# A change to a kernel

A Trainium2 kernel in raw Bass. Each change is traced through the code before it is run; then its result is given, and at the end why.

## The inputs

From the reference program:

~~~python
D_MODEL = 1024
BATCH = 1
SEQ = 2048
DEPTH = 1
DEC_BATCH = 8
DEC_SEQ = 8
PAST_LEN = 4096
PAGE_SIZE = 128
MIX_WIDTH = D_MODEL
ATT_HEADS = 8
ATT_KV_HEADS = 2
ATT_HEAD_DIM = 64
ATT_GROUP = ATT_HEADS // ATT_KV_HEADS
WINDOW = 128
ATT_BLOCK = WINDOW
ATT_SCALE = ATT_HEAD_DIM ** -0.5
ML_HEADS = 4
ML_V_DIM = 128
ML_QK_DIM = 64
ML_CHUNK = 64
ML_SCALE = ML_QK_DIM ** -0.5
D_FF = 2816
CONV_W = 3
EPS = 1e-6
ATT_Q_W = ATT_HEADS * ATT_HEAD_DIM
ATT_KV_W = ATT_KV_HEADS * ATT_HEAD_DIM
ML_QK_W = ML_HEADS * ML_QK_DIM
ML_V_W = ML_HEADS * ML_V_DIM
IN_WIDTH = ATT_Q_W + 2 * ATT_KV_W + 2 * ML_QK_W + 2 * ML_V_W + 2 * ML_HEADS
kernel_name = "hymba_swa_sink_mlstm_convffn_step"
_drawn_inputs = setup_inputs
def setup_inputs(seed: int = 0) -> dict:
    key = jax.random.key(seed)
    ks = jax.random.split(key, 24)
    f32 = jnp.float32
    nrm = lambda k, shape, s: jax.random.normal(k, shape, f32) * s
    b_gates = jnp.concatenate([
        nrm(ks[11], (DEPTH, ML_HEADS), 0.1),
        3.0 + nrm(ks[12], (DEPTH, ML_HEADS), 0.5)], axis=-1)
    return {
        "x_prompt": nrm(ks[0], (BATCH, SEQ, D_MODEL), 1.0),
        "x_sample": nrm(ks[1], (DEC_BATCH, DEC_SEQ, D_MODEL), 1.0),
        "cache_attn_k": nrm(ks[2], (DEPTH, DEC_BATCH, WINDOW, ATT_KV_HEADS, ATT_HEAD_DIM), 1.0),
        "cache_attn_v": nrm(ks[3], (DEPTH, DEC_BATCH, WINDOW, ATT_KV_HEADS, ATT_HEAD_DIM), 1.0),
        "state_mlstm_C": nrm(ks[4], (DEPTH, DEC_BATCH, ML_HEADS, ML_V_DIM, ML_QK_DIM), 0.1),
        "state_mlstm_n": nrm(ks[5], (DEPTH, DEC_BATCH, ML_HEADS, ML_QK_DIM), 0.1),
        "state_mlstm_m": nrm(ks[6], (DEPTH, DEC_BATCH, ML_HEADS), 1.0),
        "cache_ffn_conv": nrm(ks[7], (DEPTH, DEC_BATCH, CONV_W - 1, D_FF), 1.0),
        "norm_mix_w": 1.0 + nrm(ks[8], (DEPTH, D_MODEL), 0.02),
        "w_in": nrm(ks[9], (DEPTH, D_MODEL, IN_WIDTH), D_MODEL ** -0.5),
        "b_gates": b_gates,
        "q_norm_w": 1.0 + nrm(ks[13], (DEPTH, ATT_HEAD_DIM), 0.02),
        "k_norm_w": 1.0 + nrm(ks[14], (DEPTH, ATT_HEAD_DIM), 0.02),
        "sinks": nrm(ks[15], (DEPTH, ATT_HEADS), 0.5),
        "ml_norm_w": 1.0 + nrm(ks[16], (DEPTH, ML_V_W), 0.02),
        "w_out": nrm(ks[17], (DEPTH, MIX_WIDTH, D_MODEL), MIX_WIDTH ** -0.5),
        "norm_ffn_w": 1.0 + nrm(ks[18], (DEPTH, D_MODEL), 0.02),
        "w_ffn_in": nrm(ks[19], (DEPTH, D_MODEL, 2 * D_FF), D_MODEL ** -0.5),
        "conv_w": nrm(ks[20], (DEPTH, CONV_W, D_FF), CONV_W ** -0.5),
        "conv_b": nrm(ks[21], (DEPTH, D_FF), 0.02),
        "w_down": nrm(ks[22], (DEPTH, D_FF, D_MODEL), D_FF ** -0.5),
    }
def setup_inputs(seed=0):
    import zlib
    import numpy as np
    out = dict(_drawn_inputs(seed))
    spreads = {}
    factors = {'q_norm_w': 8.0,
     'k_norm_w': 2.9,
     'sinks': 64.0,
     'ml_norm_w': 6.984,
     'norm_ffn_w': 2.904,
     'conv_b': 5.636}
    for name, (base, spread) in spreads.items():
        noise = np.random.default_rng([zlib.crc32(name.encode()), seed]).standard_normal(out[name].shape)
        drawn = base * np.exp(spread * noise) if base else spread * noise
        out[name] = __import__('jax').numpy.asarray(drawn.astype(out[name].dtype))
    for name, factor in factors.items():
        out[name] = (out[name] * factor).astype(out[name].dtype)
    return out
~~~

## The kernel

This version passes the check below. Parts that the changes do not touch are left out, as marked.

~~~python
from contextlib import ExitStack
import concourse.bass as bass
from concourse import mybir
F32 = mybir.dt.float32
F32R = mybir.dt.float32r
ALU = mybir.AluOpType
ACT = mybir.ActivationFunctionType
AX = mybir.AxisListType.X
P = 128
D = 1024
KC = D // P
SEQ = 2048
NT = SEQ // P
SB, ST = 8, 8
NS = SB * ST
HQ, HKV, HD = 8, 2, 64
GQ = HQ // HKV
WIN = 128
MH, MQK, MV = 4, 64, 128
# ... lines 20 to 27 left out
ATT_W = HQ * HD + 2 * HKV * HD
QW = HQ * HD
KVW = HKV * HD
MLQ = MH * MQK
# ... lines 32 to 37 stand in the diff
    @property
    def n(self):
        return 2 * self.i + self.c
    @property
    def h(self):
        return self.i + self.c // 2
    def __add__(self, k):
        return Tile(self.i, self.c + k)
    def __sub__(self, k):
        return Tile(self.i, self.c - k)
def wait(eng, sem, value):
    if isinstance(value, int) and value <= 0:
        return
    eng.wait_ge(sem, value)
class Steps:
    def __init__(self, sem, per=1):
        self.sem, self.per = sem, per
    def mark(self, ins):
        ins.then_inc(self.sem, 1)
    def wait(self, eng, tile, step=None):
        step = self.per - 1 if step is None else step
        wait(eng, self.sem, self.per * tile.n + step + 1)
class Landed:
    def __init__(self, sems, per=1):
        self.sems, self.per = sems, per
    def mark(self, dma, tile):
        dma.then_inc(self.sems[tile.p], 16)
    def wait(self, eng, tile):
        wait(eng, self.sems[tile.p], 16 * self.per * (tile.h + 1))
def mm3(nc, out, a_hi, a_lo, b_hi, b_lo, first, last):
    nc.tensor.matmul(out, a_hi, b_hi, start=first, stop=False)
    nc.tensor.matmul(out, a_hi, b_lo, start=False, stop=False)
    return nc.tensor.matmul(out, a_lo, b_hi, start=False, stop=last)
class Stage:
    def __init__(self, nc, ctx, tag):
        self.nc, self.ctx, self.tag, self.sems = nc, ctx, tag, []
        ctx.callback(self.clear)
# ... lines 75 to 77 left out
    def sb(self, name, shape, dt=F32):
        return self.ctx.enter_context(self.nc.sbuf_tensor(f"{self.tag}_{name}", shape, dt))
    def twin(self, name, shape):
        at = (self.nc.sbuf_base + 31) // 32 * 32
        raw = self.sb(f"{name}_raw", shape)
        return raw, self.nc.alloc_sbuf_tensor_at(f"{self.tag}_{name}_lo", shape, F32R, offset=at)
    def sem(self, name):
        self.sems.append(self.nc.alloc_semaphore(name=f"{self.tag}_{name}"))
        return self.sems[-1]
    def steps(self, name, per=1):
        return Steps(self.sem(name), per)
    def landed(self, name, per=1):
        return Landed([self.sem(f"{name}0"), self.sem(f"{name}1")], per)
    def banks(self):
        return [self.ctx.enter_context(self.nc.psum_tensor(f"{self.tag}_bank{b}", [P, 512], F32)) for b in range(8)]
def tiles_loop(eng, step, first, last, peel=14):
# ... lines 94 to 100 left out
class Weight:
    def __init__(self, keep, name, width):
        self.width = width
        at = (keep.nc.sbuf_base + 31) // 32 * 32
        self.offset = at
        raw = keep.sb(f"{name}_raw", [P, KC * width])
        self.raw = raw[:, :].rearrange("p (c n) -> p c n", c=KC)
        self.lo_buf = keep.nc.alloc_sbuf_tensor_at(f"{keep.tag}_{name}_lo", [P, KC * width], F32R, offset=at)
        self.lo = self.lo_buf[:, :].rearrange("p (c n) -> p c n", c=KC)
        self.landed = [keep.sem(f"{name}_landed{n}") for n in range(KC // 2)]
    def load(self, sp, columns):
        self.loads = 2 * 16 * len(columns)
        for c in range(KC):
            at = 0
            for src in columns:
                n = src.shape[-1]
                sp.dma_start(self.raw[:, c, at:at + n], src[c * P:(c + 1) * P, :]).then_inc(self.landed[c // 2], 16)
                at += n
    def use(self, k, name):
        self.hi_buf = k.sb(f"{name}_hi", [P, KC * self.width], F32R)
        self.hi = self.hi_buf[:, :].rearrange("p (c n) -> p c n", c=KC)
        self.rounded, self.split = k.sem(f"{name}_rounded"), k.sem(f"{name}_split")
    def use_over(self, k, offset):
        self.hi_buf = k.nc.alloc_sbuf_tensor_at(f"{k.tag}_next_hi", [P, KC * self.width], F32R, offset=offset)
        self.hi = self.hi_buf[:, :].rearrange("p (c n) -> p c n", c=KC)
        self.hi_offset = offset
        self.rounded, self.split = k.sem("next_rounded"), k.sem("next_split")
    def round(self, nc, act, chunks=range(KC)):
        for c in chunks:
            act.wait_ge(self.landed[c // 2], self.loads)
            nc.scalar.activation(self.hi[:, c, :], self.raw[:, c, :], ACT.Copy).then_inc(self.rounded, 1)
    def subtract(self, nc, dve, chunks=range(KC)):
        for c in chunks:
# ... lines 134 to 139 stand in the diff
        built, landed = k.sem("built"), k.sem("landed")
        block = ctx.enter_context(nc.Block())
        @block.sync
        def _(sp):
# ... lines 144 to 150 left out
            ):
                sp.dma_start(dst[:, :], src).then_inc(landed, 16)
# ... lines 153 to 162 left out
        def _(pool):
# ... lines 164 to 188 left out
            select(C["sel_j"][:, :].rearrange("k (a j t) -> k a j t", j=GQ, t=ST), [[0, P // 32], [-1, GQ], [0, ST]], 0, 1, 1.0)
            select(C["mask_s8"][:, :], [[1, WIN + ST]], 0, -1, NEG, op=ALU.is_gt)
            select(C["mask_s8"][:, :], [[-1, WIN + ST]], WIN, 1, NEG, op=ALU.is_ge)
# ... lines 192 to 208 stand in the diff
        xvar = k.sb("xvar", [P, 1])
        xr = k.sb("xr", [P, 1])
        qss = k.sb("qss", [P, HQ + HKV])
        qvar = k.sb("qvar", [P, HQ + HKV])
        qr = k.sb("qr", [P, HQ + HKV])
        qu = k.sb("qu", [P, QW + KVW])
        qn = k.sb("qn", [P, QW])
        kn = k.sb("kn", [P, KVW])
# ... lines 217 to 232 left out
        ckT = k.sb("ckT", [P, SB, WIN + ST])
        vnew = k.sb("vnew", [ST, SB, KVW])
        qTs = k.sb("qTs", [P, SB, GQ * ST])
        mask_s = k.sb("mask_s", [P, WIN + ST])
        sink_s = k.sb("sink_s", [P, HKV])
        ss = k.sb("ss", [P, 4, WIN + ST])
# ... lines 239 to 245 stand in the diff
        x_square = k.steps("x_square")
        x_var = k.steps("x_var")
# ... lines 248 to 252 left out
        h_out = k.landed("h_out", 2)
        proj = k.steps("proj", 2)
        z_ready = k.steps("z_ready", 2)
# ... lines 256 to 260 left out
        qk_normed = k.steps("qk_normed", 2)
        v_kept = k.steps("v_kept")
        qk_turned = k.steps("qk_turned", 2)
        q_kept = k.steps("q_kept")
        k_kept = k.steps("k_kept")
# ... lines 266 to 274 left out
        o_ready = k.steps("o_ready")
        o_out = k.landed("o_out")
        k_out, v_out = k.sem("k_out"), k.sem("v_out")
        def rows(t):
            return NS if t.c == NT else P
        samp = Tile(0, NT)
# ... lines 281 to 292 stand in the diff
            def load_x(t):
                x_normed.wait(sp, t - 2)
                if t.c == NT:
                    x_in.mark(sp.dma_start(x[0:NS, t.p, :], ins["x_sample"].rearrange("b t d -> (b t) d")), t)
# ... lines 297 to 308 left out
            def store_o(t):
                o_ready.wait(sp, t)
# ... lines 311 to 313 left out
            sp.dma_start(ck[:, :, :], ins["cache_attn_k"][0].rearrange("b s k d -> s b (k d)")).then_inc(s_in, 16)
            sp.dma_start(cv[:, :, :], ins["cache_attn_v"][0].rearrange("b s k d -> s b (k d)")).then_inc(s_in, 16)
            for b_ in range(SB):
                for cache, out in ((ins["cache_attn_k"], outs["k_sample"]), (ins["cache_attn_v"], outs["v_sample"])):
                    sp.dma_start(out[0, b_, 0:WIN - ST].rearrange("s k d -> s (k d)"),
                                 cache[0, b_, ST:WIN].rearrange("s k d -> s (k d)")).then_inc(s_out, 16)
            store_h(Tile(0, 0))
            load_ahead(sp)
            def period(t):
                load_x(t + 2) if not (isinstance(t.c, int) and isinstance(t.i, int) and t.c + 2 > NT) else None
                store_h(t + 1)
# ... lines 325 to 330 stand in the diff
            v_kept.wait(sp, last)
            sp.dma_start(outs["v_prompt"][0, 0].rearrange("s k d -> s (k d)"), v[:, last.p, :]).then_inc(v_out, 16)
            z_ready.wait(sp, samp)
            vs = z[0:NS, samp.p, QW + KVW:ATT_W]
            for b_ in range(SB):
                rows_b = z[b_ * ST:(b_ + 1) * ST, samp.p, QW + KVW:ATT_W]
                sp.dma_start(vnew[:, b_, :], rows_b).then_inc(s_vnew, 16)
                sp.dma_start(outs["v_sample"][0, b_, WIN - ST:WIN].rearrange("s k d -> s (k d)"), rows_b).then_inc(s_out, 16)
# ... lines 339 to 348 stand in the diff
            h_out.wait(sp, samp - 1)
            o_out.wait(sp, last)
            o_out.wait(sp, last - 1)
        @block.tensor
        def _(pe):
            def turn_h(t):
                r = rows(t)
                x_normed.wait(pe, t)
                for b in range(2):
                    if b == 0:
                        q_kept.wait(pe, t - 2)
                    elif not (isinstance(t.i, int) and t.c < 2):
                        z_ready.wait(pe, t - 1, 0)
# ... lines 362 to 366 left out
            def project(t, g):
                r = rows(t)
                lo, hi = ((0, QW), (QW, ATT_W))[g]
                if g == 0:
                    h_split.wait(pe, t)
                z_ready.wait(pe, t - 1, g)
                for c in range(KC):
                    if isinstance(t.i, int) and t.c == 0 and g == 0:
                        pe.wait_ge(w.split, c + 1)
                    a = slice(c * P, c * P + r)
                    ins_ = mm3(nc, bank[g][0:r, 0:hi - lo], h_hi[:, t.p, a], h_lo[:, t.p, a],
                               w.hi[:, c, lo:hi], w.lo[:, c, lo:hi], c == 0, c == KC - 1)
                proj.mark(ins_)
            def turn_p(t, first=False):
                for b in range(4):
                    s_exp.wait(pe, t, b // 2)
                    for hh in range(2):
                        h = 2 * b + hh
                        for part in ((1,) if first else (0, 1)):
                            at = hh * 256 + part * P
                            ins_ = nc.tensor.transpose(bank[4 + b][:, at:at + P],
                                                       s[:, h * 256 + part * P:h * 256 + (part + 1) * P], C["ident"][:, :])
                    p_turned.mark(ins_)
# ... lines 390 to 394 left out
                    ins_ = nc.tensor.transpose(bank[2][:, j * P:j * P + r], qn[0:r, j * P:(j + 1) * P], C["ident"][0:r, 0:r])
                qk_turned.mark(ins_)
                o_ready.wait(pe, t - 2)
                qk_turned.mark(nc.tensor.transpose(bank[3][:, 0:r], kn[0:r, :], C["ident"][0:r, 0:r]))
            def values(t, first=False):
# ... lines 400 to 403 left out
                for h in range(HQ):
                    kv = h // GQ
# ... lines 406 to 433 left out
            def period(t):
                static = isinstance(t.i, int)
# ... lines 436 to 442 left out
                if not (static and t.c == 0):
                    values(t - 1, first=static and t.c == 1)
# ... lines 445 to 468 stand in the diff
                part = slice(kv * HD, (kv + 1) * HD)
                for b4 in range(4):
# ... lines 471 to 482 stand in the diff
            for g in range(4):
                kv, bq = g // 2, g % 2
                for b4 in range(4):
                    b_ = bq * 4 + b4
                    out = bank[3][b4 * 32:(b4 + 1) * 32, g * HD:(g + 1) * HD]
                    nc.tensor.matmul(out, psT[:, g, b4 * 32:(b4 + 1) * 32], cv[:, b_, kv * HD:(kv + 1) * HD], start=True, stop=False)
# ... lines 489 to 494 stand in the diff
                r = rows(t)
                x_in.wait(act, t)
# ... lines 497 to 499 left out
            def round_h(t):
                r = rows(t)
                h_out.wait(act, t - 2)
                proj.wait(act, t - 2)
# ... lines 504 to 508 left out
            def keep_z(t, g):
                r = rows(t)
                lo, hi = ((0, QW), (QW, ATT_W))[g]
                proj.wait(act, t, g)
                if g == 0:
                    z_scaled.wait(act, t - 2)
                else:
                    v_kept.wait(act, t - 2)
                z_ready.mark(nc.scalar.activation(z[0:r, t.p, lo:hi], bank[g][0:r, 0:hi - lo], ACT.Copy))
# ... lines 518 to 532 left out
            def keep_p(t, first=False):
                for b in range(2):
                    p_turned.wait(act, t, b)
                    pv.wait(act, t - 1)
                    parts = slice(1, 2) if first else slice(0, 2)
                    dst = pT[:, b * 512:(b + 1) * 512].rearrange("p (h a r) -> p h a r", h=2, a=2)[:, :, parts, :]
                    src = bank[4 + b][:, :].rearrange("p (h a r) -> p h a r", h=2, a=2)[:, :, parts, :]
                    p_kept_a.mark(nc.scalar.activation(dst, src, ACT.Copy))
# ... lines 541 to 547 left out
            def period(t):
                static = isinstance(t.i, int)
                ahead = not (static and t.c + 2 > NT)
# ... lines 551 to 559 left out
                else:
                    next_w.round(nc, act, range(3))
# ... lines 562 to 581 stand in the diff
                r = rows(t)
                x_square.wait(dve, t)
# ... lines 584 to 591 left out
            def split_h(t):
                r = rows(t)
                for b in range(2):
                    h_rounded.wait(dve, t, b)
                    src = h_bank[b][:, :].rearrange("p (c r) -> p c r", c=4)[:, :, 0:r]
                    hi = h_hi[:, t.p, b * 512:(b + 1) * 512].rearrange("p (c r) -> p c r", c=4)[:, :, 0:r]
# ... lines 598 to 619 left out
            def keep_p(t, first=False):
                for b in range(2, 4):
                    p_turned.wait(dve, t, b)
                    pv.wait(dve, t - 1)
                    parts = slice(1, 2) if first else slice(0, 2)
                    dst = pT[:, b * 512:(b + 1) * 512].rearrange("p (h a r) -> p h a r", h=2, a=2)[:, :, parts, :]
                    src = bank[4 + b][:, :].rearrange("p (h a r) -> p h a r", h=2, a=2)[:, :, parts, :]
                    p_kept_v.mark(nc.vector.tensor_copy(dst, src))
# ... lines 628 to 658 left out
            def denominators(t):
                s_exp.wait(dve, t)
# ... lines 661 to 666 stand in the diff
                norm_x(Tile(0, t0))
            split_h(Tile(0, 0))
# ... lines 669 to 673 left out
            def period(t):
                static = isinstance(t.i, int)
                ahead = not (static and t.c + 2 > NT)
# ... lines 677 to 681 left out
                if not (static and t.c == 0):
                    keep_p(t - 1, first=static and t.c == 1)
                if ahead:
                    split_h(t + 2)
# ... lines 686 to 711 stand in the diff
                src = bank[4 + g // 2][:, (g % 2) * 256:(g % 2) * 256 + WIN + ST]
# ... lines 713 to 715 left out
            nc.vector.reduce_max(stat[:, 0, :], ss[:, :, :], axis=AX).then_inc(s_dve, 1)
            dve.wait_ge(s_dve, 2)
            sink_g = sink_s[:, :].unsqueeze(2).broadcast_to([P, HKV, 2])
            four = lambda a: a.rearrange("p (k b) -> p k b", k=HKV)
            nc.vector.tensor_tensor(four(stat[:, 1, :]), four(stat[:, 0, :]), sink_g, ALU.max).then_inc(s_dve, 1)
# ... lines 721 to 736 stand in the diff
                                    stat[:, 7, :].unsqueeze(2).broadcast_to([P, 4, HD]), ALU.mult).then_inc(s_os, 1)
        @block.gpsimd
        def _(pool):
# ... lines 740 to 744 left out
            def keep_v(t):
                r = rows(t)
                z_ready.wait(pool, t, 1)
                pv.wait(pool, t - 1)
                v_kept.mark(nc.gpsimd.tensor_tensor(v[0:r, t.p, :], z[0:r, t.p, QW + KVW:ATT_W], C["ones"][0:r, 0:KVW], ALU.mult))
            def square_z(t):
                r = rows(t)
                z_ready.wait(pool, t, 1)
# ... lines 753 to 760 left out
            def weigh_qk(t):
                r = rows(t)
                z_scaled.wait(pool, t)
                qk_turned.wait(pool, t - 1)
                qk_normed.mark(nc.gpsimd.tensor_tensor(
                    qn[0:r, :].rearrange("p (j k d) -> p k j d", k=HKV, d=HD),
# ... lines 767 to 773 stand in the diff
            square_z(Tile(0, 0))
            rstd_z(Tile(0, 0))
            weigh_qk(Tile(0, 0))
            def period(t):
                static = isinstance(t.i, int)
                if not (static and t.c + 2 > NT):
                    rstd_x(t + 2)
                square_z(t + 1)
                rstd_z(t + 1)
# ... lines 783 to 802 stand in the diff
        ig = k.sb("ig", [MH, P])
        fg = k.sb("fg", [MH, P])
        nab = k.sb("nab", [MH, P])
# ... lines 806 to 828 left out
        h1 = k.sb("h1", [P, MLV])
        eo = k.sb("eo", [P, MLV])
# ... lines 831 to 839 stand in the diff
        rows_a = k.steps("rows_a", 5)
        mid = k.steps("mid", 3)
# ... lines 842 to 860 left out
        o_ready = k.steps("o_ready")
# ... lines 862 to 866 left out
        samp = Tile(0, NT)
        last = Tile(0, NT - 1)
# ... lines 869 to 888 left out
        def need(eng, name, n=1):
            eng.wait_ge(ev[name], n)
        block = ctx.enter_context(nc.Block())
        @block.sync
        def _(sp):
            def load_h(t):
                proj.wait(sp, t - 2)
                dst = hh[:, t.p, :, :].bitcast(F32)
                if t.c == NT:
                    cut = lambda x_: x_.rearrange("p a (c r) -> p (a c) r", r=P)[:, :, 0:NS]
                    h_in.mark(sp.dma_start(cut(dst), cut(h_dram[NT])), t)
                else:
                    h_in.mark(sp.dma_start(dst, h_dram[bass.ds(t.n, 1)].rearrange("a p b n -> (a p) b n")), t)
            def store_o(t):
# ... lines 903 to 914 stand in the diff
                if not (isinstance(t.i, int) and t.c < 1):
                    store_o(t - 1)
# ... lines 917 to 920 left out
            for j in range(2):
                for hd in range(2):
                    sp.dma_start(outs["C_prompt"][0, 0, 2 * j + hd], Cp[:, j * P + hd * MQK:j * P + (hd + 1) * MQK]).then_inc(prompt_out, 16)
# ... lines 924 to 926 left out
            with nc.allow_non_contiguous_dma(reason="four stabilisers"):
                sp.dma_start(outs["m_prompt"][0, 0, :].rearrange("(h a) -> h a", a=1), m[:, last.p, P - 1:P]).then_inc(prompt_out, 16)
# ... lines 929 to 933 left out
            sp.dma_start(outs["n_sample"][0].rearrange("b h d -> b (h d)"), nn[:, :]).then_inc(ev["out"], 16)
            for hd in range(MH):
                need(sp, "Cn", hd + 1)
                sp.dma_start(outs["C_sample"][0, :, hd].rearrange("b v d -> v b d"), Cn[:, hd]).then_inc(ev["out"], 16)
            need(sp, "joined")
            o_ready.wait(sp, samp)
# ... lines 940 to 945 stand in the diff
        def _(pe):
            def project(t, g):
                r = rows(t)
                if g == 0:
                    h_in.wait(pe, t)
                z_ready.wait(pe, t - 1 if g < 2 else t, (g - 2) % G)
                for c in range(KC):
                    at = slice(c * P, c * P + r)
                    ins_ = mm3(nc, bank[g % 2][0:r, 0:GW], hh[:, t.p, 0, at], hh[:, t.p, 1, at],
                               w.hi[:, c, g * GW:(g + 1) * GW], w.lo[:, c, g * GW:(g + 1) * GW], c == 0, c == KC - 1)
                proj.mark(ins_)
            def turn(t):
                r = rows(t)
                z_ready.wait(pe, t, 1)
                joined.wait(pe, t - 1)
                for n in range(4):
                    ins_ = nc.tensor.transpose(bank[2][:, n * P:n * P + r], z[0:r, t.p, QM + n * P:QM + (n + 1) * P], C["ident"][0:r, 0:r])
                turned.mark(ins_)
                for n in range(2):
                    ins_ = nc.tensor.transpose(bank[3][0:MH, n * P:n * P + r], z[0:r, t.p, n * MH:(n + 1) * MH], C["ident"][0:r, 0:r])
# ... lines 966 to 984 left out
                    ins_ = nc.tensor.transpose(bank[7][:, n * MH:(n + 1) * MH], R[:, n, :], C["ident"][0:MH, 0:MH])
                mid.mark(ins_)
            def sums(t):
# ... lines 988 to 1000 left out
                capped.wait(pe, t)
                for j in range(2):
# ... lines 1003 to 1010 stand in the diff
                project(t + 1, 1)
                project(t + 1, 2)
# ... lines 1013 to 1019 left out
                    nc.tensor.transpose(bank[4][:, (2 * j + hd) * P:(2 * j + hd + 1) * P], CT[:, j, hd * MVE:hd * MVE + MV], C["ident"][:, :])\
# ... lines 1021 to 1023 left out
            z_ready.wait(pe, samp)
            for q in range(4):
                num_kept.wait(pe, last)
                for n in range(4):
                    b_, j = (4 * q + n) // 2, (4 * q + n) % 2
# ... lines 1029 to 1032 left out
                ins_ = nc.tensor.transpose(bank[7][:, j * SB:(j + 1) * SB], n0[:, j * P:(j + 1) * P], C["ident"][0:SB, 0:SB])
# ... lines 1034 to 1049 left out
                nc.tensor.transpose(bank[7][0:NS, n * MH:(n + 1) * MH], R[:, n, 0:NS], C["ident"][0:MH, 0:MH])
# ... lines 1051 to 1053 left out
            sig(nc.tensor.transpose(bank[7][0:SB, 16 + MH * SB:16 + MH * SB + MH], sc, C["ident"][0:MH, 0:MH]), "mid")
# ... lines 1055 to 1075 left out
                ins_ = nc.tensor.transpose(bank[5][0:NS, hd * P:(hd + 1) * P], iT[:, hd, :], C["ident"][:, :])
# ... lines 1077 to 1085 left out
        def _(act):
            def keep_z(t, g):
                r = rows(t)
                proj.wait(act, t, g)
                if g == 0:
                    turned.wait(act, t - 2)
                    vx_kept.wait(act, t - 2)
                    kw_done.wait(act, t - 2)
                    o_exp.wait(act, t - 2)
                z_ready.mark(nc.scalar.activation(z[0:r, t.p, g * GW:(g + 1) * GW], bank[g % 2][0:r, 0:GW], ACT.Copy))
# ... lines 1096 to 1119 left out
            def exp_o(t):
                r = rows(t)
                z_ready.wait(act, t)
                o_sig.wait(act, t - 1, 0)
                o_exp.mark(nc.scalar.activation(eo[0:r, :], z[0:r, t.p, OM:ML_W], ACT.Exp, scale=-1.0))
            def keep_num(t):
                summed.wait(act, t, 0)
# ... lines 1127 to 1134 stand in the diff
                forget(t)
                keep_z(t + 1, 1)
# ... lines 1137 to 1195 left out
                rows_v.mark(nc.vector.tensor_scalar(dsc[:, :], C["ident"][0:MH, 0:MH], R[:, 1, P - 1:P], None, ALU.mult))
# ... lines 1197 to 1416 left out
class Position(Tile):
    def __init__(self, n):
        super().__init__(0, n)
# ... lines 1420 to 1437 left out
class Group:
    def __init__(self, index, base, prompt, samples, item):
        self.index, self.base, self.pn, self.sample = index, base, prompt, samples > 0
        self.TG = prompt + samples
        self.H = self.TG // 2
        self.ntile = (self.TG + P - 1) // P
        self.items = [(j, g) for j in range(self.ntile) for g in range(2)]
        self.NI = len(self.items)
        self.item = item
# ... lines 1447 to 1465 left out
def late(nc, ident, mhalf, ins, outs, o_dram, x1_dram, h2_dram, conv_cols, halo):
# ... lines 1467 to 1474 left out
    with ExitStack() as ctx:
# ... lines 1476 to 1481 left out
        def put(name, at, shape, dt=F32):
# ... lines 1483 to 1519 left out
        bank = k.banks()
# ... lines 1521 to 1528 left out
        proj, x_added = k.steps("proj", 2), k.steps("x_added", 2)
        x_square, x_var, x_rstd, x_normed = (k.steps(n) for n in ("x_square", "x_var", "x_rstd", "x_normed"))
        h_turned, h_kept = k.steps("h_turned", 2), k.steps("h_kept", 2)
        x1_out, h_out = k.landed("x1_out"), k.sem("h_out")
# ... lines 1533 to 1567 left out
        FIRST, LAST = (groups[0], 0), (groups[-1], NP - 1)
# ... lines 1569 to 1572 left out
        def a_slot(buf, slot, G, shift=0):
# ... lines 1574 to 1591 left out
        def b_piece(u, q):
            raw, lo, hi = b_raw[u], b_lo[u], b_hi[u]
# ... lines 1594 to 1615 left out
        def kept_parts(p, b):
# ... lines 1617 to 1620 left out
            for half in range(2):
                lo, hi = max(at_, half * G.H), min(end_, (half + 1) * G.H)
# ... lines 1623 to 1628 left out
        def _(sp):
# ... lines 1630 to 1714 left out
            for G in groups:
# ... lines 1716 to 1724 left out
                H = groups[G.index + 1]
# ... lines 1726 to 1768 left out
            def project(p, g):
                o_split.wait(pe, p)
                x_added.wait(pe, p - 1, g)
                for c in range(KC):
                    if p.c == 0 and g == 0:
                        pe.wait_ge(w_ready, c + 1)
                    a = slice(c * P, c * P + p.rows)
                    n = slice(g * 512, (g + 1) * 512)
                    ins_ = mm3(nc, bank[g][0:p.rows, :], o_hi[p.p][:, a], o_lo[p.p][:, a], w_hi[:, c, n], w_lo[:, c, n], c == 0, c == KC - 1)
                proj.mark(ins_)
# ... lines 1779 to 1871 left out
        def _(act):
# ... lines 1873 to 1901 left out
            def round_b(r, u, q):
# ... lines 1903 to 1908 left out
                raw, _, hi = b_piece(u, q)
                nc.scalar.activation(hi, raw, ACT.Copy).then_inc(b_rounded, 1)
            def round_d(r, x):
                w_din(act, r, 15)
                raw, hi, _ = d_parts(r)
# ... lines 1914 to 1921 left out
            def round_act_last(q, x):
                lo, hi = pieces(LAST)[q]
# ... lines 1924 to 2020 left out
        def _(dve):
# ... lines 2022 to 2057 left out
            def split_b(r, u, q):
# ... lines 2059 to 2062 left out
                raw, lo, hi = b_piece(u, q)
                nc.vector.tensor_tensor(lo, raw, hi.bitcast(F32), ALU.subtract).then_inc(b_split, 1)
            def split_d(r, x):
                w_drnd(dve, r, x)
                raw, hi, lo = d_parts(r)
                nc.vector.tensor_tensor(lo[:, d_half(x)], raw[:, d_half(x)], hi[:, d_half(x)].bitcast(F32), ALU.subtract).then_inc(d_split, 1)
            def split_act(r, x, q=0):
                lo, hi = pieces(r)[q]
# ... lines 2071 to 2162 left out
            def turn_over(G):
                H = groups[G.index + 1]
# ... lines 2165 to 2293 left out
def constant_buffers(nc, ctx):
    def sb(name, shape):
        return ctx.enter_context(nc.sbuf_tensor(name, shape, F32))
# ... lines 2297 to 2303 left out
def trunk_step(nc, ins, outs, h_dram, o_dram, x1_dram, h2_dram):
    rows = SB * (CW - 1)
    with ExitStack() as outer:
        def kept(name, shape):
            return outer.enter_context(nc.sbuf_tensor(name, shape, F32))
        ident = kept("ident", [P, P])
        mhalf = kept("mhalf", [P, HQ + HKV])
        with ExitStack() as inner:
# ... lines 2312 to 2326 stand in the diff
_INS = ["x_prompt", "x_sample", "cache_attn_k", "cache_attn_v", "state_mlstm_C", "state_mlstm_n", "state_mlstm_m",
        "cache_ffn_conv", "norm_mix_w", "w_in", "b_gates", "q_norm_w", "k_norm_w", "sinks", "ml_norm_w", "w_out",
# ... lines 2329 to 2336 left out
def kernel(**inputs):
# ... lines 2338 to 2349 left out
    h_dram = nc.dram_tensor("h_parts", (NT + 1, P, 2, D), F32, kind="Internal").ap()
    o_dram = nc.dram_tensor("mixed", (SEQ + NS, D), F32, kind="Internal").ap()
# ... lines 2352 to 2356 left out
~~~

## The check

Each version is built for the chip and then run in the instruction-level simulator with its race detector on. The run must end, and the outputs must be finite and agree with the reference within bounds. A version can fail by a data race, a semaphore race, a deadlock, NaN or inf, wrong values, a read of memory that it has not written, or a refusal by the build. The simulator fills memory that was never written with NaN and refuses most reads of bytes that still belong to an earlier tile.

## Change 1, to the kernel above

~~~diff
--- before.py
+++ after.py
@@ -32,6 +32,8 @@
 MLV = MH * MV
 ML_W = 2 * MH + 2 * MLQ + 2 * MLV
 IN_W = ATT_W + ML_W
+ML_G = 4
+ML_GW = ML_W // ML_G
 class Tile:
     def __init__(self, i, c):
         self.i, self.c, self.p = i, c, c % 2
@@ -134,6 +136,45 @@
             dve.wait_ge(self.rounded, c + 1)
             nc.vector.tensor_tensor(self.lo[:, c, :], self.raw[:, c, :], self.hi[:, c, :].bitcast(F32),
                                     ALU.subtract).then_inc(self.split, 1)
+class MlstmStart:
+    def __init__(self, ahead):
+        self.w = Weight(ahead, "ml_w", ML_W)
+        self.h_in = ahead.landed("ml_h_in")
+        self.proj = ahead.steps("ml_proj", ML_G)
+        self.z_ready = ahead.steps("ml_z_ready", ML_G)
+        self.os = ahead.sb("os", [P, 4, HD])
+        self.os_out = ahead.sem("os_out")
+    def use_over(self, k, w_offset, h_offset, x_offset):
+        self.w.use_over(k, w_offset)
+        self.h_offset, self.z_offset = h_offset, x_offset
+        self.hh = k.nc.alloc_sbuf_tensor_at("att_next_hh", [P, 2, 2, D], F32R, offset=h_offset)
+        self.z = k.nc.alloc_sbuf_tensor_at("att_next_z", [P, 2, ML_W], F32, offset=x_offset)
+    def load_h(self, sp, h_dram, t):
+        self.h_in.mark(sp.dma_start(self.hh[:, t.p, :, :].bitcast(F32), h_dram[bass.ds(t.n, 1)].rearrange("a p b n -> (a p) b n")), t)
+    def project(self, nc, pe, bank, g):
+        t = Tile(0, 0)
+        if g == 0:
+            self.h_in.wait(pe, t)
+        if g >= 2:
+            self.z_ready.wait(pe, t, g - 2)
+        for c in range(KC):
+            if g == 0:
+                pe.wait_ge(self.w.split, c + 1)
+            at, n = slice(c * P, (c + 1) * P), slice(g * ML_GW, (g + 1) * ML_GW)
+            ins_ = mm3(nc, bank[g % 2][:, 0:ML_GW], self.hh[:, 0, 0, at], self.hh[:, 0, 1, at],
+                       self.w.hi[:, c, n], self.w.lo[:, c, n], c == 0, c == KC - 1)
+        self.proj.mark(ins_)
+    def keep_z(self, nc, act, bank, g):
+        t = Tile(0, 0)
+        self.proj.wait(act, t, g)
+        self.z_ready.mark(nc.scalar.activation(self.z[:, 0, g * ML_GW:(g + 1) * ML_GW], bank[g % 2][:, 0:ML_GW], ACT.Copy))
+def store_os(sp, o_dram, start):
+    for kv in range(HKV):
+        for bq in range(2):
+            for b4 in range(4):
+                tok = SEQ + (bq * 4 + b4) * ST
+                sp.dma_start(o_dram[tok:tok + ST, kv * GQ * HD:(kv + 1) * GQ * HD].rearrange("t (j d) -> j t d", j=GQ),
+                             start.os[b4 * 32:(b4 + 1) * 32, 2 * kv + bq, :]).then_inc(start.os_out, 16)
 def constants(nc, C, ins, load_ahead):
     with ExitStack() as ctx:
         k = Stage(nc, ctx, "const")
@@ -192,17 +233,20 @@
             select(C["blk"][:, :], [[-ST, SB]], 0, 1, 0.0, op=ALU.is_ge, in_=C["ones"][0:NS, 0:SB])
             select(C["blk"][:, :], [[ST, SB]], ST - 1, -1, 0.0, op=ALU.is_ge)
             pool.wait_ge(built, count[0])
-def attention(nc, C, ins, outs, h_dram, o_dram, w, next_w, load_ahead):
+def attention(nc, C, ins, outs, h_dram, o_dram, w, start, load_ahead):
     with ExitStack() as ctx:
         k = Stage(nc, ctx, "att")
+        next_w = start.w
         w.use(k, "w")
         k.sb("w_rest", [P, KC * (next_w.width - 2 * w.width)])
-        next_w.use_over(k, w.offset)
+        h_offset = (nc.sbuf_base + 31) // 32 * 32
+        h_hi = k.sb("h_hi", [P, 2, D], F32R)
+        h_lo = k.sb("h_lo", [P, 2, D], F32R)
+        x_offset = (nc.sbuf_base + 31) // 32 * 32
         x = k.sb("x", [P, 2, D])
         square = k.sb("square", [P, D])
         hn = k.sb("hn", [P, D])
-        h_hi = k.sb("h_hi", [P, 2, D], F32R)
-        h_lo = k.sb("h_lo", [P, 2, D], F32R)
+        start.use_over(k, w.offset, h_offset, x_offset)
         z = k.sb("z", [P, 2, ATT_W])
         zz = k.sb("zz", [P, QW + KVW])
         xss = k.sb("xss", [P, 2])
@@ -239,7 +283,8 @@
         stat = k.sb("stat", [P, 8, 4])
         psT = k.sb("psT", [P, 4, P])
         psnT = k.sb("psnT", [ST, 4, P])
-        os_ = k.sb("os", [P, 4, HD])
+        os_ = start.os
+        kn_s = k.sb("kn_s", [NS, KVW])
         bank = k.banks()
         h_bank = (bank[2], bank[0])
         x_in = k.landed("x_in")
@@ -281,12 +326,8 @@
         s_in, sT_done, s_mask, s_keep, s_score, s_dve, s_act, s_turn, s_pv, s_os = (
             k.sem(n) for n in ("s_in", "s_turned", "s_mask", "s_keep", "s_score", "s_dve", "s_act", "s_turn", "s_pv", "s_os"))
         s_vnew, s_out = k.sem("s_vnew"), k.sem("s_out")
-        def store_os(eng, kv):
-            for bq in range(2):
-                for b4 in range(4):
-                    tok = SEQ + (bq * 4 + b4) * ST
-                    eng.dma_start(o_dram[tok:tok + ST, kv * GQ * HD:(kv + 1) * GQ * HD].rearrange("t (j d) -> j t d", j=GQ),
-                                  os_[b4 * 32:(b4 + 1) * 32, 2 * kv + bq, :]).then_inc(s_out, 16)
+        def key_rows(t):
+            return kn_s if t.c == NT else kn
         block = ctx.enter_context(nc.Block())
         @block.sync
         def _(sp):
@@ -325,6 +366,11 @@
                 if not (isinstance(t.i, int) and t.c < 2):
                     store_o(t - 2)
             tiles_loop(sp, period, 0, NT)
+            proj.wait(sp, samp)
+            h_out.wait(sp, samp)
+            h_out.wait(sp, samp - 1)
+            start.load_h(sp, h_dram, Tile(0, 0))
+            start.load_h(sp, h_dram, Tile(0, 1))
             store_o(Tile(0, NT - 2))
             store_o(Tile(0, NT - 1))
             last = Tile(0, NT - 1)
@@ -339,10 +385,8 @@
             qk_normed.wait(sp, samp)
             for b_ in range(SB):
                 sp.dma_start(outs["k_sample"][0, b_, WIN - ST:WIN].rearrange("s k d -> s (k d)"),
-                             kn[b_ * ST:(b_ + 1) * ST, :]).then_inc(s_out, 16)
-            sp.wait_ge(s_os, 1)
-            store_os(sp, 0)
-            sp.wait_ge(s_out, 16 * (2 * SB + 2 * SB + 4 * 4))
+                             kn_s[b_ * ST:(b_ + 1) * ST, :]).then_inc(s_out, 16)
+            sp.wait_ge(s_out, 16 * (2 * SB + 2 * SB))
             sp.wait_ge(k_out, 16)
             sp.wait_ge(v_out, 16)
             h_out.wait(sp, samp)
@@ -445,24 +489,26 @@
                 scores(t, first=static and t.c == 0)
             tiles_loop(pe, period, 0, NT)
             last = Tile(0, NT - 1)
-            turn_p(last)
-            qk_normed.wait(pe, samp)
-            o_ready.wait(pe, last - 1)
-            for j in range(GQ):
-                ins_ = nc.tensor.transpose(bank[2][:, j * P:j * P + NS], qn[0:NS, j * P:(j + 1) * P], C["ident"][0:NS, 0:NS])
-            qk_turned.mark(ins_)
-            qk_turned.mark(nc.tensor.transpose(bank[3][:, 0:NS], kn[0:NS, :], C["ident"][0:NS, 0:NS]))
-            values(last)
             pe.wait_ge(s_in, 32)
             for b in range(2):
                 z_ready.wait(pe, samp, b)
                 for c in range(4):
                     ins_ = nc.tensor.transpose(bank[b][:, c * P:(c + 1) * P], ck[:, b * 4 + c, :], C["ident"][:, :])
                 ins_.then_inc(sT_done, 1)
+            qk_normed.wait(pe, samp)
+            o_ready.wait(pe, last - 1)
+            for j in range(GQ):
+                ins_ = nc.tensor.transpose(bank[2][:, j * P:j * P + NS], qn[0:NS, j * P:(j + 1) * P], C["ident"][0:NS, 0:NS])
+            qk_turned.mark(ins_)
+            qk_turned.mark(nc.tensor.transpose(bank[3][:, 0:NS], kn_s[:, :], C["ident"][0:NS, 0:NS]))
+            turn_p(last)
+            values(last)
             p_kept_v.wait(pe, last)
             nc.tensor.matmul(bank[7][:, 0:WIN + ST], C["sel_t"][:, :], C["mask_s8"][:, :], start=True, stop=True)
             nc.tensor.matmul(bank[7][:, 256:256 + HKV], C["sel_j"][:, :], C["sink_rows"][:, :], start=True, stop=True).then_inc(s_mask, 1)
             pe.wait_ge(s_keep, 5)
+            pe.wait_ge(s_act, 1)
+            k_kept.wait(pe, samp)
             p_kept_a.wait(pe, last)
             for g in range(4):
                 kv, bq = g // 2, g % 2
@@ -471,12 +517,15 @@
                     ins_ = nc.tensor.matmul(bank[4 + kv][b4 * 32:(b4 + 1) * 32, bq * 256:bq * 256 + WIN + ST],
                                             qTs[part, bq * 4 + b4, :], ckT[part, bq * 4 + b4, :], start=True, stop=True)
             ins_.then_inc(s_score, 1)
+            start.project(nc, pe, bank, 0)
+            start.project(nc, pe, bank, 1)
             pe.wait_ge(s_act, 6)
             pe.wait_ge(s_keep, 7)
             for g in range(4):
                 nc.tensor.transpose(bank[6][:, g * P:(g + 1) * P], ss[:, g, 0:WIN], C["ident"][:, :])
                 ins_ = nc.tensor.transpose(bank[7][0:ST, g * P:(g + 1) * P], ss[:, g, WIN:WIN + ST], C["ident"][:, :])
             ins_.then_inc(s_turn, 1)
+            start.project(nc, pe, bank, 2)
             pe.wait_ge(s_dve, 9)
             pe.wait_ge(s_vnew, 16 * SB)
             o_ready.wait(pe, last)
@@ -489,6 +538,7 @@
                     ins_ = nc.tensor.matmul(out, psnT[:, g, b4 * 32:(b4 + 1) * 32], vnew[:, b_, kv * HD:(kv + 1) * HD],
                                             start=False, stop=True)
             ins_.then_inc(s_pv, 1)
+            start.project(nc, pe, bank, 3)
         @block.scalar
         def _(act):
             def square_x(t):
@@ -562,20 +612,20 @@
                 exps(t)
             tiles_loop(act, period, 0, NT)
             last = Tile(0, NT - 1)
-            keep_p(last)
             qk_turned.wait(act, samp, 0)
             src = bank[2][:, :].rearrange("p (j r) -> p j r", j=GQ)[:, :, 0:NS].rearrange("p j (b t) -> p b j t", t=ST)
             for b_ in range(SB):
                 ins_ = nc.scalar.activation(qTs[:, b_, :].rearrange("p (j t) -> p j t", j=GQ), src[:, b_], ACT.Copy)
             ins_.then_inc(s_act, 1)
+            keep_p(last)
             next_w.round(nc, act, range(3, KC))
             act.wait_ge(s_dve, 5)
             for g in range(4):
                 nc.scalar.activation(ss[:, g, :], ss[:, g, :], ACT.Exp, bias=stat[:, 2, g:g + 1],
                                      accum_out=stat[:, 4, g:g + 1]).then_inc(s_act, 1)
             nc.scalar.activation(stat[:, 5, :], stat[:, 3, :], ACT.Exp).then_inc(s_act, 1)
-            act.wait_ge(s_os, 1)
-            store_os(act, 1)
+            for g in range(ML_G):
+                start.keep_z(nc, act, bank, g)
         @block.vector
         def _(dve):
             def var_x(t):
@@ -661,6 +711,14 @@
                 s_den.mark(nc.vector.tensor_tensor(den[:, :], ssum[:, :], esink[:, :], ALU.add))
                 s_den.wait(dve, t, 0)
                 s_den.mark(nc.vector.reciprocal(rden[:, :], den[:, :]))
+            def keep_cache():
+                nc.vector.memset(stat[:, 0, :], 0.0).then_inc(s_keep, 1)
+                nc.vector.memset(stat[:, 1, :], 0.0).then_inc(s_keep, 1)
+                nc.vector.memset(stat[:, 6, :], 0.0).then_inc(s_keep, 1)
+                for b in range(2):
+                    dve.wait_ge(sT_done, b + 1)
+                    nc.vector.tensor_copy(ckT[:, b * 4:(b + 1) * 4, 0:WIN], bank[b][:, :].rearrange("p (b s) -> p b s", b=4)).then_inc(s_keep, 1)
+                next_w.subtract(nc, dve, range(1))
             w.subtract(nc, dve)
             for t0 in range(2):
                 var_x(Tile(0, t0))
@@ -686,26 +744,20 @@
                 if not (static and t.c == 0):
                     keep_o(t - 1)
                 softmax_stats(t, first=static and t.c == 0)
+                if static and t.c == NT - 1:
+                    keep_cache()
                 denominators(t)
             tiles_loop(dve, period, 0, NT)
             last = Tile(0, NT - 1)
-            keep_p(last)
             qk_turned.wait(dve, samp, 1)
             k_kept.mark(nc.vector.tensor_copy(ckT[:, :, WIN:WIN + ST], bank[3][:, 0:NS].rearrange("p (b t) -> p b t", t=ST)))
-            next_w.subtract(nc, dve, range(1))
+            keep_p(last)
+            next_w.subtract(nc, dve, range(1, 2))
             keep_o(last)
-            k_kept.wait(dve, samp)
-            dve.wait_ge(s_act, 1)
-            nc.vector.memset(stat[:, 0, :], 0.0).then_inc(s_keep, 1)
-            nc.vector.memset(stat[:, 1, :], 0.0).then_inc(s_keep, 1)
-            nc.vector.memset(stat[:, 6, :], 0.0).then_inc(s_keep, 1)
-            for b in range(2):
-                dve.wait_ge(sT_done, b + 1)
-                nc.vector.tensor_copy(ckT[:, b * 4:(b + 1) * 4, 0:WIN], bank[b][:, :].rearrange("p (b s) -> p b s", b=4)).then_inc(s_keep, 1)
             dve.wait_ge(s_mask, 1)
             nc.vector.tensor_copy(mask_s[:, :], bank[7][:, 0:WIN + ST]).then_inc(s_keep, 1)
             nc.vector.tensor_copy(sink_s[:, :], bank[7][:, 256:256 + HKV]).then_inc(s_keep, 1)
-            next_w.subtract(nc, dve, range(1, 3))
+            next_w.subtract(nc, dve, range(2, 3))
             dve.wait_ge(s_score, 1)
             dve.wait_ge(s_keep, 7)
             for g in range(4):
@@ -721,16 +773,14 @@
             dve.wait_ge(s_dve, 3)
             nc.vector.tensor_scalar(stat[:, 2, :], stat[:, 1, :], -1.0, None, ALU.mult).then_inc(s_dve, 1)
             nc.vector.tensor_tensor(four(stat[:, 3, :]), sink_g, four(stat[:, 1, :]), ALU.subtract).then_inc(s_dve, 1)
-            next_w.subtract(nc, dve, range(3, 5))
+            next_w.subtract(nc, dve, range(3, KC))
             dve.wait_ge(s_act, 6)
             nc.vector.tensor_tensor(stat[:, 6, :], stat[:, 4, :], stat[:, 5, :], ALU.add).then_inc(s_dve, 1)
             dve.wait_ge(s_dve, 6)
             nc.vector.reciprocal(stat[:, 7, :], stat[:, 6, :]).then_inc(s_dve, 1)
-            next_w.subtract(nc, dve, range(5, 6))
             dve.wait_ge(s_turn, 1)
             nc.vector.tensor_copy(psT[:, :, :], bank[6][:, :].rearrange("p (g r) -> p g r", g=4)).then_inc(s_dve, 1)
             nc.vector.tensor_copy(psnT[:, :, :], bank[7][0:ST, :].rearrange("p (g r) -> p g r", g=4)).then_inc(s_dve, 1)
-            next_w.subtract(nc, dve, range(6, KC))
             dve.wait_ge(s_pv, 1)
             dve.wait_ge(s_dve, 9)
             nc.vector.tensor_tensor(os_[:, :, :], bank[3][:, 0:4 * HD].rearrange("p (g d) -> p g d", g=4),
@@ -767,7 +817,7 @@
                     qu[0:r, 0:QW].rearrange("p (k j d) -> p k j d", k=HKV, d=HD),
                     C["q_norm"][0:r, :].unsqueeze(1).unsqueeze(1).broadcast_to([r, HKV, GQ, HD]), ALU.mult))
                 qk_normed.mark(nc.gpsimd.tensor_tensor(
-                    kn[0:r, :].rearrange("p (h d) -> p h d", d=HD), qu[0:r, QW:QW + KVW].rearrange("p (h d) -> p h d", d=HD),
+                    key_rows(t)[0:r, :].rearrange("p (h d) -> p h d", d=HD), qu[0:r, QW:QW + KVW].rearrange("p (h d) -> p h d", d=HD),
                     C["k_norm"][0:r, :].unsqueeze(1).broadcast_to([r, HKV, HD]), ALU.mult))
             rstd_x(Tile(0, 0))
             rstd_x(Tile(0, 1))
@@ -783,20 +833,21 @@
                 if static and t.c == NT - 1:
                     qk_turned.wait(pool, t)
                     pool.dma_start(outs["k_prompt"][0, 0].rearrange("s k d -> s (k d)"), kn[:, :]).then_inc(k_out, 16)
-                    pool.wait_ge(k_out, 16)
                 weigh_qk(t + 1)
                 keep_v(t)
             tiles_loop(pool, period, 0, NT)
-def mlstm(nc, C, ins, outs, h_dram, o_dram, w):
+def mlstm(nc, C, ins, outs, h_dram, o_dram, start):
     QM, KM, VM, OM = 2 * MH, 2 * MH + MLQ, 2 * MH + 2 * MLQ, 2 * MH + 2 * MLQ + MLV
-    G = 4
-    GW = ML_W // G
+    G, GW = ML_G, ML_GW
     slot = [(h % 2) * 2 + h // 2 for h in range(MH)]
     with ExitStack() as ctx:
         k = Stage(nc, ctx, "ml")
+        w = start.w
         assert (nc.sbuf_base + 31) // 32 * 32 == w.hi_offset
         k.sb("w_hi", [P, KC * w.width])
+        assert (nc.sbuf_base + 31) // 32 * 32 == start.h_offset
         hh = k.sb("hh", [P, 2, 2, D], F32R)
+        assert (nc.sbuf_base + 31) // 32 * 32 == start.z_offset
         z = k.sb("z", [P, 2, ML_W])
         q_T = k.sb("q_T", [P, 2 * P])
         k_T = k.sb("k_T", [P, 2 * P])
@@ -831,9 +882,7 @@
         sg = k.sb("sg", [P, MLV])
         o = k.sb("o", [P, 2, MLV])
         bank = k.banks()
-        h_in = k.landed("h_in")
-        proj = k.steps("proj", G)
-        z_ready = k.steps("z_ready", G)
+        h_in, proj, z_ready = start.h_in, start.proj, start.z_ready
         turned = k.steps("turned", 2)
         qk_kept = k.steps("qk_kept", 2)
         rows_v = k.steps("rows_v", 9)
@@ -903,12 +952,11 @@
                 o_ready.wait(sp, t)
                 r = rows(t)
                 o_out.mark(sp.dma_start(o_dram[bass.ds(t.n * P, r), QW:QW + MLV], o[0:r, t.p, :]), t)
-            load_h(Tile(0, 0))
-            load_h(Tile(0, 1))
             sp.dma_start(C0[:, :, :], ins["state_mlstm_C"][0].rearrange("b h v d -> v (b h) d")).then_inc(ev["state_in"], 16)
             sp.dma_start(n0[:, :], ins["state_mlstm_n"][0].rearrange("b h d -> b (h d)")).then_inc(ev["state_in"], 16)
             with nc.allow_non_contiguous_dma(reason="32 stabilisers"):
                 sp.dma_start(m0[:, :], ins["state_mlstm_m"][0].rearrange("b h -> h b")).then_inc(ev["state_in"], 16)
+            store_os(sp, o_dram, start)
             def period(t):
                 if not (isinstance(t.i, int) and t.c + 2 > NT):
                     load_h(t + 2)
@@ -940,6 +988,7 @@
             sp.dma_start(o_dram[SEQ:SEQ + NS, QW:QW + MLV], o[0:NS, 0, :]).then_inc(ev["out"], 16)
             sp.wait_ge(prompt_out, 16 * 9)
             need(sp, "out", 16 * 7)
+            sp.wait_ge(start.os_out, 16 * 16)
             o_out.wait(sp, last)
             o_out.wait(sp, last - 1)
         @block.tensor
@@ -1003,8 +1052,6 @@
                     ins_ = nc.tensor.matmul(bank[(4, 7)[j]][:, 0:2 * MVE], kw[:, j * P:(j + 1) * P],
                                             vx[:, 2 * j:2 * j + 2, :].rearrange("s h v -> s (h v)"), start=True, stop=True)
                 summed.mark(ins_)
-            for g in range(G):
-                project(Tile(0, 0), g)
             def period(t):
                 project(t + 1, 0)
                 turn(t)
@@ -1127,8 +1174,6 @@
                 h_done.wait(act, t - 1)
                 for j in range(2):
                     num_kept.mark(nc.scalar.activation(num[:, j * 2 * MVE:(j + 1) * 2 * MVE], bank[5 + j][:, 0:2 * MVE], ACT.Copy))
-            for g in range(G):
-                keep_z(Tile(0, 0), g)
             def period(t):
                 keep_z(t + 1, 0)
                 keep_qk(t)
@@ -2312,15 +2357,15 @@
             C = constant_buffers(nc, inner)
             C["ident"], C["mhalf"] = ident, mhalf
             ahead = Stage(nc, inner, "ahead")
-            ml_w = Weight(ahead, "ml_w", ML_W)
+            start = MlstmStart(ahead)
             w_in = ins["w_in"][0]
             def load_ml_w(sp):
-                ml_w.load(sp, [w_in[:, IN_W - 2 * MH:IN_W], w_in[:, ATT_W:IN_W - 2 * MH]])
+                start.w.load(sp, [w_in[:, IN_W - 2 * MH:IN_W], w_in[:, ATT_W:IN_W - 2 * MH]])
             with ExitStack() as first_ctx:
                 att_w = Weight(Stage(nc, first_ctx, "first"), "att_w", ATT_W)
                 constants(nc, C, ins, lambda sp: att_w.load(sp, [ins["w_in"][0][:, 0:ATT_W]]))
-                attention(nc, C, ins, outs, h_dram, o_dram, att_w, ml_w, load_ml_w)
-            mlstm(nc, C, ins, outs, h_dram, o_dram, ml_w)
+                attention(nc, C, ins, outs, h_dram, o_dram, att_w, start, load_ml_w)
+            mlstm(nc, C, ins, outs, h_dram, o_dram, start)
         conv_cols = kept("conv_cols", [P, FC * (rows + CW + 1)])
         halo = kept("halo", [P, FC * (CW - 1)])
         late(nc, ident, mhalf, ins, outs, o_dram, x1_dram, h2_dram, conv_cols, halo)
~~~

### Trace

1. The diff in order.
- Constants `ML_G`, `ML_GW` (1544/4 = 386).
- `MlstmStart`: owns `ml_w`, semaphores `h_in`, `proj`, `z_ready`, buffer `os` and `os_out` in stage "ahead"; aliases `hh`, `z` at two offsets; projects tile 0 into banks 0/1.
- `store_os`: 16 DMAs on `os_out`.
- `attention`: `h_hi`, `h_lo` move ahead of `x`; `use_over` moves later; new `kn_s`, `key_rows`.
- SP: `load_h` of tiles 0 and 1; k_sample from `kn_s`; the `s_os` wait and `store_os` go.
- PE: cache transposes first, then qk turn, `turn_p`, `values`; extra waits; `start.project` 0 to 3.
- ACT: qTs before `keep_p`; `keep_z` 0 to 3 at the end.
- DVE: `keep_cache` in period 15; subtracts spread differently.
- Pool: `k_out` wait gone.
- `mlstm`: two asserts added; first loads, projections and copies gone; `store_os` and its wait added.
- `trunk_step`: passes `start`.

2. Do the offsets agree? Attention weights: raw 8*768*4 = 24576, `w_hi` 24576, `w_rest` 8*8*4 = 256, total 49408. In `mlstm`, `w_hi` is 8*1544*4 = 49408. So `h_offset` is the same in both. `h_hi` plus `h_lo` are 16384 bytes, `hh` is 2*2*1024*4 = 16384, so `z_offset` agrees too. All of these are multiples of 32. `z` takes 12352 bytes over `x` (8192), `square` (4096) and 64 bytes of `hn`; the later `z` of attention is untouched. `os` is allocated in "ahead" before `att_w`, so the base is common. The asserts hold.

3. May the DMA into `hh` meet live `h_hi`/`h_lo`? SP runs `proj.wait(sp, samp)`: 2*16+2 = 34, the last matmul reading both. `h_out.wait(sp, samp)`: h = 8, value 16*2*9 = 288; `samp - 1`: 16*2*8 = 256. So the stores reading those buffers have landed, and h_dram tiles 0 and 1 are in DRAM before the loads. The rounding and splitting precede `proj` through `h_split`. Closed.

4. May `keep_z` on ACT overwrite live `x`? Slot 0 of `z` is 6176 bytes, over all of `x` slot 0 and half of slot 1. ACT waits on the new `proj`, which PE increments after `pe.wait_ge(s_keep, 5)`; `keep_cache` gives that count in DVE period 15, after the `norm_x` of tile 16, since PE's projection of 16 needed it. `x_in` of 16 was waited for by `square_x`. Closed by `s_keep`.

5. `keep_cache` in the DVE loop: can it deadlock? It waits on `sT_done`; PE issues those transposes after scores(15), with `s_in` 32 and `z_ready(samp, b)`. `softmax_stats(15)` stands before `keep_cache`, so ACT's exps are not starved. `next_w.subtract(range(1))` waits on `rounded` 1, from `next_w.round(nc, act, range(3))` in the not-ahead branch, period 15, printed before `exps(t)`. ACT does not need `denominators(15)` there. No cycle. s_keep counts: 3 memsets + 2 copies = 5, mask 6, sink 7, matching the waits.

6. Banks 0 and 1 for the cache transposes: each waits for `z_ready(samp, b)`, so ACT has emptied that bank. DVE reads them, then `s_keep` 5 precedes `start.project(0)` into bank 0. Projection 2 reuses bank 0 after `z_ready` step 0, projection 3 bank 1 after step 1. The Trainium skill makes two engines on one bank and quadrant a collision; these waits keep them apart.

7. The PE tail. The qk turn waits for `qk_normed(samp)` and `o_ready(14)`; `turn_p(15)` waits for `s_exp`. ACT now takes qTs first and DVE k_kept first, both fed by the qk turn that PE issues first. So `p_turned` follows without a cycle. `values`' own waits are in left-out lines; the copies out of banks 2 and 3 now come earlier on their engines than before, which only strengthens them. The score matmuls read qTs after `s_act` 1 and ckT after `k_kept(samp)` plus `s_keep` 5, replacing the DVE waits removed.

8. `start.project(0)` waits for `split` up to 8. DVE reaches `subtract(3, KC)` after `s_score`, which PE posted before the projection, and ACT rounded chunks 3 to 7 before waiting on `s_dve` 5. Then PE waits for `s_act` 6; ACT runs four exps and one more, 1+4+1 = 6, then `keep_z(0)`. Projection 2 wants `z_ready` step 0, given after that. Projection 3 wants step 1. The sequence runs out.

9. `kn_s` is [64, 128]: Pool writes rows 0:64 for `t.c == NT` only, PE and SP read it after `qk_normed`. `kn` of tile 15 is not rewritten, so dropping Pool's `k_out` wait is harmless; SP still waits for 16. s_out: 2*8 cache copies, 8 v and 8 k, 32 in all, equal to 2*SB + 2*SB.

10. `mlstm` counts. `h_in` tile 0 and 1 give 16 on each semaphore, tile 2 follows `proj` of tile 0. `proj` and `z_ready` start at 4, so `project(1, 0)` waits for step 2 of tile 0, value 3. The semaphores live in "ahead", so the attention clear leaves them. `os_out` 16*16 = 256 fits HKV*2*4 = 16 DMAs.

11. Who orders `os` between the blocks? DVE writes it last with `s_os`, and no engine waits for `s_os` any more; SP reads it in `mlstm`. Likewise `s_os` is cleared at the stage's exit. The order rests on the end of `nc.Block()` and on `Stage.clear`, whose lines are left out. The earlier version already let `mlstm`'s matmuls read `w.lo` with no `split` wait, though there a later `s_os` wait stood behind it. Nothing printed shows this ending to be short of completion, and nothing printed proves it. This stays a moderate doubt.

12. `hh` tile 1 and `z` tile 0 are written under the "att_next" names and read under `ml`'s names at the same bytes. The bytes are written by address, with `h_in` and `z_ready` between. The new sbuf growth is 512 bytes in attention and 1024 in `mlstm`; small.

13. Forecast: no certain fault is found. The riskiest access is the `os` read in `store_os`, ordered by the block boundary; the reuse of `x` and `h_hi` is closed by `s_keep` and `proj.wait(sp, samp)`. Should the version fail, a data race on `os` or a clear race on `s_os` is the likeliest form. A pass is expected.

Verdict before the run: it passes the check (chance of passing: 70 in 100).

### Result

The version read memory that it had not written, or went out of bounds.

~~~text
RuntimeError: Attempt to read data for sbuf tensor ml_hh (id: 78) accessed memory that's potentially conflicting with
  - att_next_hh_168 (line 150, 
~~~

## Trying a fix

The message, cut after "line 150, ", says that a read through `ml_hh` (id 78) touches bytes still belonging to `att_next_hh_168`. In attention, `start.load_h` fills both slots of `self.hh`, the tensor allocated as `att_next_hh` at `h_offset`. The change then keeps `hh = k.sb("hh", [P, 2, 2, D], F32R)` in `mlstm`, a second tensor on the same 16384 bytes, and removes the two loads that wrote it. `project(t + 1, 0)` therefore first reads tile 1 through a name that has written nothing. `z` has the same slip: `start.keep_z` writes tile 0 as `att_next_z`, while `exp_o(t)` reads `ml_z`. The equal offsets asserted give address agreement only. A repair must read through the writing tensor while keeping the space reserved, as `w_hi` already does; changing the two declarations covers every later use.

~~~diff
--- before.py
+++ after.py
@@ -847,7 +847,9 @@
         k.sb("w_hi", [P, KC * w.width])
         assert (nc.sbuf_base + 31) // 32 * 32 == start.h_offset
-        hh = k.sb("hh", [P, 2, 2, D], F32R)
+        k.sb("hh", [P, 2, 2, D], F32R)
+        hh = start.hh
         assert (nc.sbuf_base + 31) // 32 * 32 == start.z_offset
-        z = k.sb("z", [P, 2, ML_W])
+        k.sb("z", [P, 2, ML_W])
+        z = start.z
         q_T = k.sb("q_T", [P, 2 * P])
         k_T = k.sb("k_T", [P, 2 * P])
~~~

Every read and write of `hh` and `z` in `mlstm` now goes through the tensors that attention filled, so ownership of those bytes does not change hands. Shapes, types, offsets and the space total stay the same, and no count moves. The remaining risk was hidden by the early stop: `os` is written last by DVE with `s_os`, for which no engine waits, and `store_os` reads it across the block boundary. That boundary probably orders it, so a pass is likelier than not. Chance of passing: 77 in 100.

The patched version passed the check.

The run confirms that reading through `start.hh` and `start.z` satisfies the checker; the patched version was not run on a chip. Engines, waits, counts and addresses stay as they were, so the patch only quiets the check and gives nothing up. The `z` hunk was not tested alone. The cause's "a name that has written nothing" holds for slot 1 only: `load_h(t + 2)` may already have written tile 2 into slot 0.

## Why change 1 failed

The rule is in the check's text: most reads of bytes "that still belong to an earlier tile" are refused, even where the later tensor lies at the same address. Before the change, `mlstm` itself issued `load_h(Tile(0, 0))` and `load_h(Tile(0, 1))` and copied tile 0 with its own `keep_z`, so the writes and reads went through one tensor. The three offset asserts make the addresses equal, so a chip, which goes by address, would take the same bytes either way.

The trace in hindsight. Step 12 stood on the fault and closed it wrongly: the bytes "are written under the "att_next" names and read under `ml`'s names", then "The bytes are written by address". It assumed that equal addresses suffice. The printed code also showed the contrast: `w = start.w` keeps the writer's own object in `mlstm`, with `k.sb("w_hi", ...)` as a reservation bound to no variable, whereas `hh` and `z` were bound to fresh tensors. Setting those three allocations side by side would have shown it.

Step 2 proved the offsets equal, which is right: 24576 + 24576 + 256 = 49408. It answers where the bytes lie, not under which tensor they are read.

Step 11's doubt about `os` is no fault that the results show: the patched version passed with the same `store_os` lines and no added wait for `s_os`. Step 13's forecast of a pass, with a race on `os` or `s_os` as the likeliest failure, was wrong because step 12 had closed the real fault. Step 11's aside that the earlier `mlstm` matmuls read `w.lo` with no `split` wait does not bear on this result.

To carry over. Where a change moves the first write of a buffer into an earlier stage through an alias at the same offset, check that the later stage reads through that same tensor object, because this checker tracks ownership by tensor as well as by address.
